# A change to a kernel

A Trainium2 kernel in raw Bass. Each change is traced through the code before it is run; then its result is given, and at the end why.

## The inputs

From the reference program:

~~~python
D_MODEL = 1024
BATCH = 1
SEQ = 256
DEPTH = 4
N_MIXERS = 3
Q_BLOCK = 128
RMS_EPS = 1e-6
SB_HEADS = 16
SB_HEAD_DIM = D_MODEL // SB_HEADS
S5_GROUP = 16
S5_GROUPS = D_MODEL // S5_GROUP
S5_STATE = 64
S5_DT_MIN = 1e-3
S5_DT_MAX = 1e-1
MLA_HEADS = 16
MLA_NOPE = 64
MLA_ROPE = 32
MLA_V = 64
MLA_Q_RANK = 384
MLA_KV_RANK = 256
ROPE_THETA = 10000.0
D_FF = 2816
N_EXPERTS = 8
TOP_K = 2
D_FF_EXPERT = 1408
N_SB = (DEPTH + 2) // 3
N_S5 = (DEPTH + 1) // 3
N_MLA = DEPTH // 3
N_DENSE = (DEPTH + 1) // 2
N_MOE = DEPTH // 2
kernel_name = 'hybrid_stickbreak_s5_mla_moe_trunk'
~~~

The reference program's inputs, by name, type and shape:

~~~text
x: float32 [1, 256, 1024]
norm_mix: float32 [4, 1024]
norm_ffn: float32 [4, 1024]
final_norm: float32 [1024]
sb_w_qkv: float32 [2, 1024, 3072]
sb_w_o: float32 [2, 1024, 1024]
s5_lambda_re: float32 [1, 64, 64]
s5_lambda_im: float32 [1, 64, 64]
s5_log_dt: float32 [1, 64]
s5_b_re: float32 [1, 64, 64, 16]
s5_b_im: float32 [1, 64, 64, 16]
s5_c_re: float32 [1, 64, 16, 64]
s5_c_im: float32 [1, 64, 16, 64]
s5_d: float32 [1, 1024]
s5_w_glu: float32 [1, 1024, 2048]
mla_w_in: float32 [1, 1024, 672]
mla_q_norm: float32 [1, 384]
mla_w_q_b: float32 [1, 384, 1536]
mla_kv_norm: float32 [1, 256]
mla_w_kv_b: float32 [1, 256, 2048]
mla_w_o: float32 [1, 1024, 1024]
ffn_w_gate_up: float32 [2, 1024, 5632]
ffn_w_down: float32 [2, 2816, 1024]
moe_w_router: float32 [2, 1024, 8]
moe_b_router: float32 [2, 8]
moe_w_gate_up: float32 [2, 8, 1024, 2816]
moe_w_down: float32 [2, 8, 1408, 1024]
~~~

## The kernel

This version passes the check below. Parts that the changes do not touch are left out, as marked.

~~~python
from contextlib import ExitStack
import numpy as np
import concourse.bass as bass
from concourse import mybir
F32 = mybir.dt.float32
F32R = mybir.dt.float32r
U32 = mybir.dt.uint32
I32 = mybir.dt.int32
ALU = mybir.AluOpType
ACT = mybir.ActivationFunctionType
AX = mybir.AxisListType
P = 128
D = 1024
L = 256
TT = L // P
KC = D // P
# ... lines 17 to 31 left out
C_ID, C_POW, C_TRI, C_ONE, C_CAUSAL, C_IOTA, C_LOWER, C_ONES, C_COS, C_SIN, C_SEL = (
# ... lines 33 to 75 left out
        both = (w + P) // 2
# ... lines 77 to 88 left out
def weight_pieces():
    pieces = []
    base = {}
# ... lines 92 to 102 left out
    def mark(name):
        base[name] = len(pieces)
# ... lines 105 to 119 left out
    mark("s5")
# ... lines 121 to 132 left out
    return pieces, base
# ... lines 134 to 139 left out
    for p0, (name, ix, r0, nr, c0, nc_) in enumerate(pieces):
# ... lines 141 to 143 left out
def hybrid_trunk(nc, consts, gain_cols, w_all, x_in, norm_mix, norm_ffn, final_norm, lam_re_in, lam_im_in,
                 log_dt_in, s5_bc, s5_skip, mla_q_norm, mla_kv_norm, w_router,
                 b_router, moe_w_gate_up, moe_w_down, out):
    pieces, base = weight_pieces()
    DCOLS = widths(D)
    GU_D, GU_E = widths(FF), widths(FE)
# ... lines 150 to 152 left out
    with ExitStack() as ctx:
# ... lines 154 to 159 left out
        PS = ctx.enter_context(nc.psum_tensor("PS", [P, 8, 512], F32))
# ... lines 161 to 170 left out
        stat = sb("stat", [P, 4, 4])
# ... lines 172 to 177 left out
        ident = cst[:, C_ID:C_ID + P]
# ... lines 179 to 206 left out
        s5m = stage(("hTf", [P, KC, L], F32), ("mm", [P, 2, 2, L], F32), ("vv_", [P, 2, L], F32), ("zz", [P, 2, L], F32),
# ... lines 208 to 211 left out
        s5g = s5m
# ... lines 213 to 249 left out
        gain_in = sem("gain_in")
# ... lines 251 to 254 left out
        nrm_sq, nrm_ms, nrm_rs, nrm_h = sem("nrm_sq"), sem("nrm_ms"), sem("nrm_rs"), sem("nrm_h")
        nrm_tp, nrm_hi, nrm_lo = sem("nrm_tp"), sem("nrm_hi"), sem("nrm_lo")
# ... lines 257 to 269 left out
        TAB0 = base["s5"] + RAW - 1
# ... lines 271 to 277 left out
        def load_piece(sp, p0, de=0):
            if TAB0 <= p0 < base["moe0"]:
# ... lines 280 to 286 left out
        def split_hi(act, p0, de=0):
            if p0 >= NP:
                return
            n = psize(p0)
            act.wait_ge(raw_in[p0 % RAW], 16 * (p0 // RAW + 1 + (KC // RAW if p0 >= TAB0 else 0))
                        + 16 * (MOE_PIECES // RAW) * de)
            if p0 >= SPL:
                act.wait_ge(w_used, p0 - SPL + 1 + MOE_PIECES * de)
            act.activation(whi[p0 % SPL][:, 0:n], raw[p0 % RAW][:, 0:n], ACT.Copy).then_inc(hi_done, 1)
        def split_lo(dve, p0, de=0):
            if p0 >= NP:
                return
            n = psize(p0)
            dve.wait_ge(hi_done, p0 + 1 + MOE_PIECES * de)
            dve.tensor_tensor(wlo[p0 % SPL][:, 0:n], raw[p0 % RAW][:, 0:n],
                              whi[p0 % SPL][:, 0:n].bitcast(F32), ALU.subtract).then_inc(lo_done, 1)
        FIRST = psize(0) // 2
        def split_first_hi(act):
            act.wait_ge(raw_in[0], 16)
            act.activation(whi[0][:, 0:FIRST], raw[0][:, 0:FIRST], ACT.Copy).then_inc(first_hi, 1)
            act.activation(whi[0][:, FIRST:2 * FIRST], raw[0][:, FIRST:2 * FIRST], ACT.Copy).then_inc(hi_done, 1)
# ... lines 308 to 314 left out
        def piece_ready(pe, p0, de=0):
# ... lines 316 to 322 left out
        def sp_program(sp):
# ... lines 324 to 327 left out
            for p0 in range(base["s5"] + RAW - 1):
# ... lines 329 to 331 left out
                if p0 == base["sb0"] + 8 + SPL + RAW:
                    s5_taps_load(sp, 0)
                    s5_powers_load(sp, 0)
                if p0 == base["sb0"] + 9 + SPL + RAW:
                    s5_taps_store(sp, 0)
                    s5_taps_load(sp, 1)
                    s5_powers_store(sp, 0)
                    s5_powers_load(sp, 1)
                for c in range(1, KC):
                    if p0 == base["dense0"] + ND["g", c] + SPL + RAW:
                        s5_powers_store(sp, c)
                        if c + 1 < KC:
                            s5_powers_load(sp, c + 1)
# ... lines 345 to 352 stand in the diff
            moe_loads(sp, 0)
            for p0 in range(base["mla"], base["moe1"]):
                load_piece(sp, p0)
            moe_loads(sp, 1)
            for t in range(TT):
                sp.wait_ge(nrm_h, TT * WHOLE[8] + t + 1)
                sp.dma_start(out[0].rearrange("(t p) d -> t p d", p=P)[t], h[:, t, :]).then_inc(out_s, 16)
            sp.wait_ge(out_s, 16 * TT)
        def moe_loads(sp, m):
            b = base[f"moe{m}"]
            with sp.Fori(0, NE) as e:
                for s in range(MOE_PIECES):
                    load_piece(sp, b + s, e)
        def x_ready(eng, n, t):
            if n == 0:
                eng.wait_ge(x_in_s[t], 16)
            else:
                eng.wait_ge(x_up, TT * (n - 1) + t + 1)
        STAGES = ["sb0", "dense0", "s5", "moe0", "mla", "dense1", "sb1", "moe1"]
        def held_back(n, count):
# ... lines 373 to 379 stand in the diff
        CHUNK_AT = {0: ((0, 0), (1, 0), (2, 0), (3, 0), (7, 0), (4, 0), (5, 0), (6, 0)),
                    1: AFTER_PROJ, 5: AFTER_PROJ,
                    4: ((4, 0), (5, 0), (6, 0), (7, 0), (2, 0), (3, 0), (4, 1), (5, 1)),
                    6: ((0, 0), (1, 0), (2, 0), (3, 0), (0, 1), (1, 1), (2, 1), (3, 1))}
        CHUNK_AT.update({3: ((4, 0), (5, 0), (6, 0), (7, 0), (4, 1), (5, 1), (6, 1), (7, 1)),
                         7: ((6, 0), (7, 0), (4, 0), (1, 0), (0, 0), (2, 0), (3, 0), (5, 0))})
        JUNK, MOST = mo["yg"], 6 * P
        def chunk(n, k):
            bank, half = CHUNK_AT[n][k]
            return PS[:, bank, half * L:half * L + L]
        def gain_of(n, k):
            return gain_t[:, n * KC + k:n * KC + k + 1]
        def turn_x(pe, n, ks):
            for k in ks:
                bank, half = CHUNK_AT[n][k]
                if half:
                    k0 = CHUNK_AT[n].index((bank, 0))
# ... lines 397 to 400 left out
                    else:
                        pe.wait_ge(nrm_hi, HI0[n] + k0 // 2 + 1)
                for t in range(TT):
                    i = pe.transpose(PS[:, bank, half * L + t * P:half * L + (t + 1) * P],
                                     x[:, t, k * P:(k + 1) * P], ident)
                i.then_inc(nrm_tp, 1)
        def rows_sq(act, n):
            for t in range(TT):
                x_ready(act, n, t)
                act.activation(h[:, t, :], x[:, t, :], ACT.Square, accum_out=stat[:, 0, t:t + 1])\
                    .then_inc(nrm_sq, 1)
        def sq_most(act, n, t):
            act.activation(JUNK[:, t, 0:MOST], x[:, t, 0:MOST], ACT.Square, accum_out=stat[:, 3, t:t + 1]).then_inc(nrm_sq, 1)
        def sq_last(act, n, t, c0=MOST):
            x_ready(act, n, t)
            act.activation(JUNK[:, t, c0:D], x[:, t, c0:D], ACT.Square, accum_out=stat[:, 0, t:t + 1]).then_inc(nrm_sq, 1)
        def xT_act(act, n, ks):
            for k in ks:
                act.wait_ge(nrm_tp, TP0[n] + k + 1)
                act.activation(xT[:, k, :], chunk(n, k), ACT.Copy).then_inc(nrm_hi, 1)
        def xT_dve(dve, n, ks):
            for k in ks:
                dve.wait_ge(nrm_tp, TP0[n] + k + 1)
                dve.tensor_copy(xT[:, k, :], chunk(n, k)).then_inc(nrm_lo, 1)
        def rows_hi(act, n, t):
            act.wait_ge(nrm_rs, TT * n + t + 1)
            act.activation(mo["hh"][:, t, :], x[:, t, :], ACT.Copy, scale=stat[:, 2, t:t + 1]).then_inc(m_hi, 1)
        def rows_lo(dve, n, t):
            dve.wait_ge(m_hi, TT * (n // 4) + t + 1)
            dve.scalar_tensor_tensor(out=mo["hl"][:, t, :], in0=x[:, t, :], scalar=stat[:, 2, t:t + 1],
                                     in1=mo["hh"][:, t, :].bitcast(F32), op0=ALU.mult, op1=ALU.subtract).then_inc(m_lo, 1)
        def norm_act(act, n):
            if n in ROUTED:
# ... lines 434 to 441 left out
                for p0 in held_back(n, 1 if n == 3 else 2):
                    split_hi(act, p0)
                return
            if n not in WHOLE:
                if n == 0:
                    act.wait_ge(cols_in, 16)
                for k in range(KC):
                    act.wait_ge(nrm_tp, TP0[n] + k + 1)
                    act.activation(hT_hi[:, k, :], chunk(n, k), ACT.Copy, scale=gain_of(n, k)).then_inc(nrm_hi, 1)
                if n == 0:
                    split_first_hi(act)
                if n == 6:
                    split_hi(act, base["sb1"] + 1)
                rows_sq(act, n)
# ... lines 456 to 472 stand in the diff
        def mean_most(dve, ts):
            CHAIN_V[0] += 1
            dve.tensor_scalar(stat[:, 1, ts], stat[:, 3, ts], 1.0 / D, EPS, ALU.mult, ALU.add).then_inc(chain_v, 1)
            dve.wait_ge(chain_v, CHAIN_V[0])
        def mean_last(dve, t):
            dve.scalar_tensor_tensor(out=stat[:, 1, t:t + 1], in0=stat[:, 0, t:t + 1], scalar=1.0 / D,
                                     in1=stat[:, 1, t:t + 1], op0=ALU.mult, op1=ALU.add).then_inc(nrm_ms, 1)
        def norm_dve(dve, n):
            if n in ROUTED:
                xT_dve(dve, n, (5, 7) if n == 3 else (7,))
                dve.wait_ge(nrm_sq, SQ0[n] + SQS[n])
                mean_last(dve, 1)
                return
            if n not in WHOLE:
                for k in range(KC):
                    dve.wait_ge(nrm_hi, HI0[n] + k + 1)
                    dve.scalar_tensor_tensor(out=hT_lo[:, k, :], in0=chunk(n, k), scalar=gain_of(n, k),
                                             in1=hT_hi[:, k, :].bitcast(F32), op0=ALU.mult, op1=ALU.subtract)\
                        .then_inc(nrm_lo, 1)
                if n == 0:
                    split_first_lo(dve)
                mean_sq(dve, n)
                if n in (0, 6):
                    for t in range(TT):
                        dve.wait_ge(nrm_rs, TT * n + t + 1)
                        dve.tensor_scalar(RS_DIAG[:, t, :], ident, stat[:, 2, t:t + 1], None, ALU.mult)\
# ... lines 499 to 504 stand in the diff
                dve.wait_ge(nrm_rs, TT * n + t + 1)
                if t == 0:
                    dve.wait_ge(gain_in, 16 * (WHOLE[n] + 1))
                dve.scalar_tensor_tensor(out=h[:, t, :], in0=x[:, t, :], scalar=stat[:, 2, t:t + 1],
                                         in1=gain[:], op0=ALU.mult, op1=ALU.mult).then_inc(nrm_h, 1)
            for p0 in held_back(n, 2):
                split_lo(dve, p0)
        def norm_pool(pool, n):
            if n == 0:
                pool.wait_ge(cst_in, 16)
            for t in range(TT):
                pool.wait_ge(nrm_ms, TT * n + t + 1)
                pool.tensor_tensor(stat[:, 2, t:t + 1], stat[:, 1, t:t + 1], cst[:, C_POW:C_POW + 1],
                                   ALU.pow).then_inc(nrm_rs, 1)
        def gain_after_sb(pool, a, n):
            pool.wait_ge(at_q, PAIRS * (a + 1))
            pool.wait_ge(at_k, PAIRS * (a + 1))
            pool.dma_start(gain[:], gain_src(n)).then_inc(gain_in, 16)
        def keep_warm(pe, bank, count):
            for _ in range(count):
                pe.matmul(PS[:, bank, :], ident, cst[:, C_IOTA:C_IOTA + 512], start=True, stop=True,
                          skip_group_check=True)
        WARM_BANK = (None, 7, 0, 4, 0, 7, 0, 7, None)
        def norm_pe(pe, n):
            if n == 0:
                pe.wait_ge(cst_in, 16)
                for t in range(TT):
                    pe.wait_ge(x_in_s[t], 16)
                    for k in range(KC):
                        bank = CHUNK_AT[0][k][0]
                        i = pe.transpose(PS[:, bank, t * P:(t + 1) * P], x[:, t, k * P:(k + 1) * P], ident)
                        if t == TT - 1:
                            i.then_inc(nrm_tp, 1)
                return
            if n == 4:
                keep_warm(pe, WARM_BANK[n], 1)
                for t in range(TT):
# ... lines 542 to 548 stand in the diff
                    o = (k % 2) * L + t * P
# ... lines 550 to 556 stand in the diff
            for t in range(TT):
                x_ready(pe, n, t)
            turn_x(pe, n, range(KC))
        def proj_pe(pe, b0, ready, n):
            for i, (c0, w) in enumerate(DCOLS):
                p = b0 + i
                piece_ready(pe, p)
                wp = wpiece(p, KC, w)
# ... lines 565 to 571 left out
        def proj_dve(dve, b0, between=None):
            for i, (c0, w) in enumerate(DCOLS):
# ... lines 574 to 578 left out
                if i < len(DCOLS) - 2:
                    split_lo(dve, b0 + i + SPL)
                    if between:
                        between()
# ... lines 583 to 598 left out
        def routed_proj_dve(dve, b0):
# ... lines 600 to 607 left out
            dve.tensor_scalar(stat[:, 1, 0:1], stat[:, 0, 0:1], 1.0 / D, EPS, ALU.mult, ALU.add).then_inc(nrm_ms, 1)
# ... lines 609 to 618 left out
        def routed_proj_act(act, b0):
            sq_last(act, 7, 0, 0)
            rows_hi(act, 7, 0)
            split_hi(act, b0 + SPL)
            act.wait_ge(x_most, 2)
            sq_most(act, 7, 1)
        def proj_act(act, b0):
            for i in range(len(DCOLS) - 1):
                split_hi(act, b0 + i + SPL)
# ... lines 628 to 674 left out
        def sb_pe(pe, a, n):
            b0 = base[f"sb{a}"]
# ... lines 677 to 753 left out
            for i in range(PAIRS + 2):
                if i < PAIRS:
                    scores(i)
                if i == 1:
                    keep_warm(pe, 7, 2)
# ... lines 759 to 767 left out
        def sb_act(act, a, n):
            b0 = base[f"sb{a}"]
            for i, (c0, w) in enumerate(DCOLS):
                split_hi(act, b0 + i + SPL)
            for i in range(3):
                split_hi(act, b0 + 3 + i + SPL)
            act.wait_ge(nrm_rs, TT * (n + 1))
            for i, (c0, w) in enumerate(DCOLS):
                act.wait_ge(w_used, b0 + 6 + i + 1)
                split_hi(act, b0 + 6 + i + SPL)
                act.activation(VV[:, 0, c0:c0 + w], PS[:, (2 * i) % 4, 0:w], ACT.Copy, scale=stat[:, 2, 0:1])\
# ... lines 779 to 782 left out
            for i in range(PAIRS + 2):
                if i < PAIRS:
# ... lines 785 to 788 left out
                    act.activation(z, z, ACT.Exp, scale=-1.0).then_inc(at_self, 1)
# ... lines 790 to 800 left out
                if i >= 2:
                    k = i - 2
                    act.wait_ge(at_pv, PAIRS * a + k + 1)
                    act.activation(hT_hi[:, k, :], PS[:, 6 + k % 2, 0:L], ACT.Copy).then_inc(at_oh, 1)
# ... lines 805 to 808 left out
        def sb_dve(dve, a, n):
            b0 = base[f"sb{a}"]
# ... lines 811 to 816 left out
            for i, (c0, w) in enumerate(DCOLS):
# ... lines 818 to 822 left out
                split_lo(dve, b0 + i + SPL)
            for i, (c0, w) in enumerate(DCOLS):
# ... lines 825 to 828 left out
                split_lo(dve, b0 + 3 + i + SPL)
            for i, (c0, w) in enumerate(DCOLS):
                dve.wait_ge(w_used, b0 + 6 + i + 1)
                dve.tensor_scalar(VV[:, 1, c0:c0 + w], PS[:, (2 * i + 1) % 4, 0:w], stat[:, 2, 1:2], None, ALU.mult)\
                    .then_inc(at_vd, 1)
                split_lo(dve, b0 + 6 + i + SPL)
# ... lines 835 to 851 left out
            if a == 0:
                s5_taps_dve(dve, 0)
# ... lines 854 to 856 left out
        def sb_pool(pool, a, n):
            def strict(t):
                for j in range(2):
                    v = t[:, j, :].rearrange("p (c q) -> p c q", q=P)[:, 0:3:2, :]
                    last = pool.affine_select(out=v, in_=v, compare_op=ALU.is_gt, fill=0.0, base=0,
# ... lines 862 to 872 left out
        JD = len(GU_D)
# ... lines 874 to 876 left out
        ND, NX = numbered(JD), numbered(len(GU_E))
        def turn_at(j):
            return (4 if j == 1 else 2) * 512
        def dense_pe(pe, f, n):
            b0 = base[f"dense{f}"]
# ... lines 882 to 897 left out
            def last_down(i, half):
                p, kc = b0 + ND["d", i], GU_D[i][1] // P
                if half == 0:
                    piece_ready(pe, p)
                    pe.wait_ge(f_lo, JD * f + i + 1)
                wp = wpiece(p, kc, D)
                for t in range(TT):
                    for c in range(kc):
                        s = slice(c * L + t * P, c * L + (t + 1) * P)
                        last = split3(pe, PS[:, 4 + 2 * t + half, :], (AHI[i % 2][:, s], ALO[i % 2][:, s]),
                                      at(wp, slice(None), c, slice(half * 512, half * 512 + 512)),
                                      False, i == JD - 1 and c == kc - 1)
                    if i == JD - 1 and (half, t) != (1, TT - 1):
# ... lines 911 to 913 left out
            for j in range(JD + 2):
                if j < JD:
                    if j >= 1:
                        pe.wait_ge(f_silu, JD * f + j)
                    gate_or_up("g", j)
                if j == JD:
                    last_down(JD - 2, 0)
                if 1 <= j <= JD:
                    pe.wait_ge(f_mul, JD * f + j)
                    for c in range(GU_D[j - 1][1] // P):
                        for t in range(TT):
                            o = turn_at(j) + c * L + t * P
                            last = pe.transpose(psf[:, o:o + P], ff["act"][:, t, c * P:(c + 1) * P], ident)
                    last.then_inc(f_tp, 1)
                if j == JD:
                    last_down(JD - 2, 1)
                elif j == JD + 1:
                    last_down(JD - 1, 0)
                    last_down(JD - 1, 1)
                elif 2 <= j:
# ... lines 934 to 936 left out
                    pe.wait_ge(f_lo, JD * f + i + 1)
# ... lines 938 to 946 left out
                if j < JD:
                    if j >= 2:
                        pe.wait_ge(f_lo, JD * f + j)
                    gate_or_up("u", j)
        def dense_act(act, f, n):
            b0 = base[f"dense{f}"]
            for j in range(JD + 2):
                if j < JD:
                    p, w = b0 + ND["g", j], GU_D[j][1]
                    act.wait_ge(w_used, p + 1)
                    if j >= 1:
                        act.wait_ge(f_mul, JD * f + j)
                    else:
                        act.wait_ge(nrm_rs, TT * (n + 1))
                    for t in range(TT):
                        i = act.activation(ff["sg"][:, t, 0:w], PS[:, t, 0:w], ACT.Silu, scale=stat[:, 2, t:t + 1])
                    i.then_inc(f_silu, 1)
                    split_hi(act, p + SPL)
                if 1 <= j <= JD:
                    m = GU_D[j - 1][1] // P * L
                    act.wait_ge(f_tp, JD * f + j)
                    act.activation(AHI[(j - 1) % 2][:, 0:m], psf[:, turn_at(j):turn_at(j) + m], ACT.Copy)\
                        .then_inc(f_hi, 1)
                if 2 <= j < JD:
                    split_hi(act, b0 + ND["d", j - 2] + SPL)
                if j < JD - 1:
                    split_hi(act, b0 + ND["u", j] + SPL)
                elif j == JD:
                    split_hi(act, b0 + ND["u", JD - 1] + SPL)
        def dense_dve(dve, f, n):
            b0 = base[f"dense{f}"]
            def low_part(j):
                m = GU_D[j][1] // P * L
                dve.wait_ge(f_hi, JD * f + j + 1)
                dve.tensor_tensor(ALO[j % 2][:, 0:m], psf[:, turn_at(j + 1):turn_at(j + 1) + m],
                                  AHI[j % 2][:, 0:m].bitcast(F32), ALU.subtract).then_inc(f_lo, 1)
            for j in range(JD):
                if f == 0 and j >= 2:
                    s5_taps_dve(dve, j - 1)
                if j >= 1:
                    low_part(j - 1)
                split_lo(dve, b0 + ND["g", j] + SPL)
                if f == 0 and j >= 1:
                    s5_powers_dve(dve, j)
                if j >= 2:
                    split_lo(dve, b0 + ND["d", j - 2] + SPL)
                p, w = b0 + ND["u", j], GU_D[j][1]
                dve.wait_ge(w_used, p + 1)
                dve.wait_ge(f_silu, JD * f + j + 1)
                for t in range(TT):
                    i = dve.scalar_tensor_tensor(out=ff["act"][:, t, 0:w], in0=PS[:, 2 + t, 0:w],
                                                 scalar=stat[:, 2, t:t + 1], in1=ff["sg"][:, t, 0:w],
                                                 op0=ALU.mult, op1=ALU.mult)
                i.then_inc(f_mul, 1)
                if j < JD - 1:
# ... lines 1002 to 1009 stand in the diff
                    if (half, t) == (1, TT - 1):
                        dve.wait_ge(w_used, b0 + 3 * JD)
                    else:
                        dve.wait_ge(f_down, 3 * f + 2 * half + t + 1)
                    i = dve.tensor_tensor(x[:, t, c], x[:, t, c], PS[:, 4 + 2 * t + half, :], ALU.add)
                    if half == 1:
                        i.then_inc(x_up, 1)
# ... lines 1017 to 1020 left out
        s5_gw, s5_ww, s5_cn = sem("s5_gw"), sem("s5_ww"), sem("s5_cn")
# ... lines 1022 to 1101 left out
        def s5_setup_act2(act):
# ... lines 1103 to 1108 left out
            act.activation(row(CO), row(ABS), ACT.Sin, scale=-1.0, bias=cst[0:ST, C_POW + 2:C_POW + 3]).then_inc(s5_a, 1)
        def s5_par_pe(pe):
            pe.wait_ge(s5_rows, 1)
            for q, src in enumerate((MAG, CO, SI, F_RE, F_IM)):
                last = pe.transpose(PS[:, 6, q * ST:(q + 1) * ST], row(src), ident[0:ST, 0:ST])
            last.then_inc(s5_parT, 1)
        def s5_par_act(act):
            act.wait_ge(s5_parT, 1)
            act.activation(s5_par[:].rearrange("p a t -> p (a t)"), PS[:, 6, 0:5 * ST], ACT.Copy)\
# ... lines 1118 to 1175 left out
        def s5_tables_pool(pool):
# ... lines 1177 to 1219 left out
            pool.memset(s5m["decay"][:, :, :, 0:1], 0.0)
            pool.memset(s5m["kb"][:], 0.0)
            glink(pool, pool.memset(s5m["xx"][:], 0.0))
            for c in range(2):
                s5_decay_pool(pool, c).then_inc(s5_dec, 1)
        def s5_decay_pool(pool, c):
            m = s5_par[:, 0, 4 * c:4 * c + 4].rearrange("p (t a) -> p t a", a=1).to_broadcast([P, 4, L // 4 - 1])
            return pool.tensor_copy(s5m["decay"][:, c % 2, :, 1:], m)
# ... lines 1228 to 1231 left out
        def s5_powers_dve(dve, c):
# ... lines 1233 to 1242 left out
            else:
                dve.wait_ge(s5_gw, 16 * c)
# ... lines 1245 to 1248 left out
            pr, pi = (pa[:, 4 * c:4 * c + 4, q, :].rearrange("p r (i a) -> p r i a", a=1).to_broadcast(shape)
                      for q in range(2))
            dve.tensor_copy(o[:, :, :, 0, :], cn_)
            dve.tensor_tensor(o[:, :, 0, 1:5, :], cr, pr, ALU.mult)
            link(dve.tensor_tensor(tmp, ci, pi, ALU.mult))
            dve.tensor_tensor(o[:, :, 1, 1:5, :], cr, pi, ALU.mult)
            link(dve.tensor_tensor(o[:, :, 0, 1:5, :], o[:, :, 0, 1:5, :], tmp, ALU.subtract))
# ... lines 1256 to 1262 stand in the diff
                ins.then_inc(chain_v, 1)
                dve.wait_ge(chain_v, k[0])
            o = ff["g_out"][:, T_W].rearrange("p (n q s) -> p n q s", n=4, q=2)
            tmp, af = ff["g_tmp"][:].rearrange("p (n s) -> p n s", n=4), ff["t_af"]
            bt = ff["t_bt"][:, 0:256].rearrange("p (q a s) -> p q a s", q=2, a=1)
            dve.wait_ge(s5_af, 80 * (c + 1))
            if c >= 1:
                dve.wait_ge(s5_ww, 16 * c)
                dve.wait_ge(s5_gp, c + 1)
# ... lines 1272 to 1279 stand in the diff
        def s5_pe(pe):
            hTf, xx, kb = s5m["hTf"], s5m["xx"], s5m["kb"]
# ... lines 1282 to 1290 stand in the diff
                    for j in range(4):
                        for r in range(4):
                            v = slice(32 * r, 32 * r + 32)
                            last = pe.matmul(PS[:, r, 64 * q:64 * q + 64], w[v, 3 - j, q, :], u[v, :, j],
                                             start=(j == 0), stop=(j == 3), skip_group_check=True)
                last.then_inc(s5_in, 1)
            def kernels(c):
                if c >= 1:
                    pe.wait_ge(s5_ke, c)
                g, b = tab_g(c), tab_b(c)
                for q in range(2):
                    for r in range(4):
                        last = pe.matmul(PS[32 * r:32 * r + 32, 6, 0:P], b[:, r, q, :],
                                         g[:, r, q, 0:4, :].rearrange("p i o -> p (i o)"), start=(q == 0), stop=(q == 1),
                                         skip_group_check=True)
                last.then_inc(s5_k, 1)
            def within(c):
                pe.wait_ge(s5_ke, c + 1)
                pe.wait_ge(s5_dd, c + 1)
                if c >= 2:
                    pe.wait_ge(s5_ge, c - 1)
                o, u = PS[:, 5 + 2 * (c % 2), 0:L], hTf[:, c, :]
                pe.matmul(o, s5m["dd"][:, c % 2, :], u, start=True, stop=False, skip_group_check=True)
                for d in range(4):
                    last = pe.matmul(by4(o)[:, :, d:4], kb[:, c % 2, d, :], by4(u)[:, :, 0:4 - d], start=False,
                                     stop=False, skip_group_check=True)
                last.then_inc(s5_cv, 1)
            def outputs(c):
                pe.wait_ge(s5_x, c + 1)
# ... lines 1320 to 1335 left out
            b0 = base["s5"]
# ... lines 1337 to 1356 left out
        def s5_act(act):
            act.wait_ge(s5_rd, 32)
            act.wait_ge(s5_dec, 2)
            act.wait_ge(s5_gw, 16 * KC)
            act.wait_ge(s5_ww, 16 * KC)
            for i in range(KC + 2):
                if i >= 2:
# ... lines 1364 to 1367 left out
                    act.activation(s5m["yt"][:, k % 2, :], PS[:, 5 + 2 * (k % 2), 0:L], ACT.Gelu_apprx_tanh)\
                        .then_inc(s5_ge, 1)
                    act.wait_ge(s5_ge, k + 1)
                    act.activation(hT_hi[:, k, :], s5m["yt"][:, k % 2, :], ACT.Copy).then_inc(s5_yh, 1)
                if i < KC:
                    if i >= 2:
                        act.wait_ge(s5_cv, i - 1)
                    act.activation(s5m["dd"][:, i % 2, :], ident, ACT.Copy, scale=dT[:, i:i + 1]).then_inc(s5_dd, 1)
                    act.wait_ge(s5_k, i + 1)
                    for r in range(4):
                        v = slice(32 * r, 32 * r + 32)
# ... lines 1379 to 1384 stand in the diff
                    act.wait_ge(x_most, 1)
                    for t in range(TT):
                        sq_most(act, 3, t)
                split_hi(act, b0 + 2 * i + SPL)
                if i >= 1:
                    act.wait_ge(s5_pr, i)
                if i == 2:
                    act.wait_ge(p_half, 1)
# ... lines 1393 to 1401 left out
                split_hi(act, b0 + 2 * i + 1 + SPL)
        def s5_dve(dve):
            vk = [CHAIN_V[0]]
            def mark(ins):
                vk[0] += 1
                ins.then_inc(chain_v, 1)
                return vk[0]
            def low(k):
                dve.wait_ge(s5_yh, k + 1)
                dve.tensor_tensor(hT_lo[:, k, :], s5m["yt"][:, k % 2, :], hT_hi[:, k, :].bitcast(F32), ALU.subtract)\
# ... lines 1412 to 1419 stand in the diff
                for q in range(2):
                    e = PS[:, 0:4, 64 * q:64 * q + 64].rearrange("p (a r) k -> p a r k", a=1).to_broadcast([P, 2, 4, 64])
                    last = dve.tensor_tensor(mm[:, q].rearrange("p a (r k) -> p a r k", r=4), e, rot, ALU.mult)
                last.then_inc(s5_m, 1)
                dve.wait_ge(s5_m, c + 1)
                n = mark(dve.tensor_tensor(vv[:, 0, :], mm[:, 0, 0, :], mm[:, 1, 1, :], ALU.subtract))
                n2 = mark(dve.tensor_tensor(vv[:, 1, :], mm[:, 0, 1, :], mm[:, 1, 0, :], ALU.add))
                d = decay[:, c % 2].rearrange("p t k -> p (t k)")
                dve.wait_ge(s5_dec, c + 1)
# ... lines 1429 to 1434 stand in the diff
                    n = mark(dve.tensor_tensor(pp[:, q], zq, tab_r(c), ALU.mult))
                if c >= 2:
                    dve.wait_ge(s5_o, c - 1)
                dve.wait_ge(chain_v, n)
                now, then = slice(1, 64), slice(0, 63)
# ... lines 1440 to 1445 stand in the diff
                low(k)
            def link(ins):
                dve.wait_ge(chain_v, mark(ins))
            b0 = base["s5"]
            for i, (c0, w) in enumerate(DCOLS):
                if i == 2:
                    break
                split_lo(dve, b0 + 2 * i + SPL)
# ... lines 1454 to 1465 left out
                split_lo(dve, b0 + 2 * i + 1 + SPL)
# ... lines 1467 to 1491 left out
            for r in range(4):
                src = afd[4 * c + r:4 * c + r + 1].rearrange("a q s -> a (q s)")
                sp.dma_start(ff["t_af"][32 * r:32 * r + 32].rearrange("p n q s -> p (n q s)"),
                             src.to_broadcast([32, 8 * P])).then_inc(s5_af, 16)
        def s5_powers_store(sp, c):
            sp.wait_ge(s5_gp, c + 1)
            sp.dma_start(tabs[c, :, T_G], ff["g_out"][:, T_G]).then_inc(s5_gw, 16)
# ... lines 1499 to 1506 stand in the diff
                if c < RAW:
                    sp.wait_ge(lo_done, base["s5"] + c)
                else:
                    sp.wait_ge(s5_o, c - RAW + 1)
                sp.dma_start(table(c)[:], tabs[c]).then_inc(raw_in[(TAB0 + c) % RAW], 16)
        m_ge, m_ovf = sem("m_ge"), sem("m_ovf")
        m_pe, m_dve = sem("m_pe"), sem("m_dve")
# ... lines 1514 to 1541 left out
        def moe_split(m, e, s):
            b = base[f"moe{m}"]
            return (b + MOE_PIECES * e + s, 0) if type(e) is int else (b + s, e)
        def moe_pe(pe, m, n):
# ... lines 1546 to 1551 left out
            for k in range(KC):
                if k % 2:
                    pe.wait_ge(nrm_lo, LO0[n] + k // 2 + 1)
                else:
                    pe.wait_ge(nrm_hi, HI0[n] + k // 2 + 1)
# ... lines 1557 to 1565 left out
            keep_warm(pe, 0, 2)
# ... lines 1567 to 1574 left out
            keep_warm(pe, 0, 1)
# ... lines 1576 to 1600 left out
            def expert(e, first, last_e, par):
# ... lines 1602 to 1614 left out
                def turn(j):
# ... lines 1616 to 1618 left out
                    for c in range(GU_E[j][1] // P):
                        last = pe.transpose(PS[:, 3, c * P:(c + 1) * P], mo["mact"][:, c * P:(c + 1) * P], ident)
                    last.then_inc(ex.tp, 1)
                def down(j, between=None):
# ... lines 1623 to 1632 left out
                    for half in range(2):
                        if half == 1 and between is not None:
                            turn(between)
# ... lines 1636 to 1645 left out
                if last_e:
                    pe.wait_ge(ex.yhi, g)
                    for t in range(TT):
                        last = pe.transpose(PS[:, 5, t * P:(t + 1) * P], mo["pick"][:, t, 1, :].bitcast(F32), ident)
# ... lines 1650 to 1671 left out
        def moe_act(act, m, n):
            act.wait_ge(m_dve, 3 * m + 2)
            act.activation(mo["gw"][:, :, 1:2], mo["gw"][:, :, 0:1], ACT.Exp).then_inc(m_ge, 1)
            def pair_hi(e, banks):
                for q, bank in enumerate(banks):
                    act.wait_ge(ex.gr, 2 * (NE * m + e) + q + 1)
                    for i in range(2):
                        act.activation(hT_hi[:, 2 * q + i, :], PS[:, bank, i * L:(i + 1) * L], ACT.Copy,
                                       scale=gain_of(n, 2 * q + i)).then_inc(ex.ghi, 1)
            def expert(e, first, last_e, par):
                g = NE * m + e
                def sp_(kind, j):
                    p, de = moe_split(m, e, NX[kind, j])
                    split_hi(act, p + SPL, de)
# ... lines 1686 to 1688 left out
                for j in range(JE + 1):
# ... lines 1690 to 1696 left out
                    if j == 0:
                        sp_("u", 0)
                        if last_e:
                            act.wait_ge(ex.pt, 2 * m + 1)
                            act.activation(mo["put"][:].rearrange("p t s -> p (t s)"), PS[:, 5, 0:L], ACT.Copy)\
# ... lines 1702 to 1705 left out
                    act.activation(MHI[(j - 1) % 2][:, 0:wm], PS[:, 3, 0:wm], ACT.Copy).then_inc(ex.ahi, 1)
# ... lines 1707 to 1714 left out
                if last_e:
                    act.wait_ge(ex.pt, 2 * m + 2)
                    act.activation(mo["yhi"][:, 0:512], PS[:, 4, :], ACT.Copy).then_inc(ex.put, 1)
                used("d", JE - 1)
                if last_e:
                    act.activation(mo["yhi"][:, 512:1024], PS[:, 5, :], ACT.Copy).then_inc(ex.yhi, 1)
                else:
                    if not first:
                        act.wait_ge(ex.stored, 16 * ((NE - 1) * m + e))
                    act.activation(mo["ysb"][:], psf[:, 2048:3072], ACT.Copy).then_inc(ex.yhi, 1)
# ... lines 1725 to 1734 left out
        def moe_dve(dve, m, n):
# ... lines 1736 to 1746 left out
            dve.wait_ge(nrm_rs, TT * (n + 1))
            dve.wait_ge(m_wr, 32 * (m + 1))
            dve.wait_ge(m_pe, 3 * m + 2)
            for t in range(TT):
                i = dve.scalar_tensor_tensor(out=lg[:, t, :], in0=PS[:, 2, t * NE:(t + 1) * NE], scalar=stat[:, 2, t:t + 1],
# ... lines 1752 to 1832 left out
            def pair_lo(e, banks):
                g = NE * m + e
                for q, bank in enumerate(banks):
                    dve.wait_ge(ex.ghi, 4 * g + 2 * q + 2)
                    for k in (2 * q, 2 * q + 1):
                        dve.scalar_tensor_tensor(out=hT_lo[:, k, :], in0=PS[:, bank, (k % 2) * L:(k % 2 + 1) * L],
                                                 scalar=gain_of(n, k), in1=hT_hi[:, k, :].bitcast(F32),
                                                 op0=ALU.mult, op1=ALU.subtract).then_inc(ex.glo, 1)
            def expert(e, first, last_e, par):
                g = NE * m + e
                def sp_(kind, j):
                    p, de = moe_split(m, e, NX[kind, j])
                    split_lo(dve, p + SPL, de)
# ... lines 1846 to 1889 left out
            held = list(held_back(n, 2 if n == 3 else 3))
            split_lo(dve, held[0])
            pair_lo(0, FIRST_BANKS)
            for p0 in held[1:]:
                split_lo(dve, p0)
# ... lines 1895 to 1902 left out
                expert(2 * pair + 1, False, False, 1)
            expert(NE - 2, False, False, 0)
            expert(NE - 1, False, True, 1)
            xadd()
            CHAIN_V[0] = mk[0]
            dve.wait_ge(ex.xa, 4 * (m + 1))
            rest_dve(dve, m)
            for t in range(TT):
# ... lines 1911 to 1917 stand in the diff
                pool.wait_ge(m_dve, 3)
            pool.dma_start(wr[:, :, 0:NE], w_router[m].rearrange("(k p) e -> p k e", p=P)).then_inc(m_wr, 16)
            pool.dma_start(rb, b_router[m].rearrange("(a e) -> a e", a=1).to_broadcast([P, NE])).then_inc(m_wr, 16)
        def router_weigh(pool, m, n):
            pool.wait_ge(cols_in, 16)
            pool.wait_ge(m_wr, 32 * (m + 1))
            g = gain_t[:, n * KC:(n + 1) * KC].rearrange("p (k a) -> p k a", a=1).to_broadcast([P, KC, NE])
            pool.tensor_tensor(wr[:, :, 0:NE], wr[:, :, 0:NE], g, ALU.mult).then_inc(m_wg, 1)
# ... lines 1926 to 1954 left out
        def rest_pe(pe, m):
            r = rest[m]
            with pe.If(tokens_left(pe, m)):
                pe.wait_ge(ex.xa, 4 * (m + 1))
                with pe.Fori(0, NE) as e:
# ... lines 1960 to 1967 left out
                    for t in range(TT):
                        last = pe.transpose(PS[:, 5, t * P:(t + 1) * P], ov["opick"][:, t, :], ident)
# ... lines 1970 to 2067 left out
        def mla_pe(pe):
            b0 = base["mla"]
# ... lines 2070 to 2080 left out
            keep_warm(pe, 6, 4)
            pe.wait_ge(l_cn, 1)
            for t in range(TT):
                for c in range(CN // P):
                    o = 2048 + c * L + t * P
                    pe.transpose(psf[:, o:o + P], cn[:, t, c * P:(c + 1) * P], ident)
                last = pe.transpose(PS[0:QH, 7, t * P:(t + 1) * P], cn[:, t, CN + ROPE - QH:CN + ROPE], ident)
            last.then_inc(l_tp, 1)
            keep_warm(pe, 0, 5)
            pe.wait_ge(l_lo, 1)
            for i in range(2):
# ... lines 2092 to 2132 left out
                for j in range(HG):
                    for t in range(TT):
                        last = pe.transpose(PS[0:QH, 4 + j // 2, (j % 2) * L + t * P:(j % 2) * L + (t + 1) * P],
                                            qt[:, t, j * QH:(j + 1) * QH], ident)
                    if j % 2:
                        last.then_inc(l_qt, 1)
            def scores(i):
                if i == 0:
                    keep_warm(pe, 2, 3)
# ... lines 2142 to 2150 left out
                pe.matmul(s[:, 0:P], ident, causal, start=False, stop=True, skip_group_check=True)
                pe.matmul(s[:, L:L + P], ident, causal, start=False, stop=True, skip_group_check=True)\
                    .then_inc(l_s, 1)
            def turn(i):
# ... lines 2155 to 2157 left out
                for c in range(3):
                    last = pe.transpose(PS[:, 4 + i % 2, c * P:(c + 1) * P], ml[f"pb{i % 4}"][:, c * P:(c + 1) * P], ident)
# ... lines 2160 to 2170 left out
            def turn_out(g):
# ... lines 2172 to 2174 left out
                for c in range(2):
                    for t in range(TT):
                        last = pe.transpose(PS[:, 3, c * L + t * P:c * L + (t + 1) * P],
                                            ml["ot"][:, g % 2, t, c * P:(c + 1) * P], ident)
# ... lines 2179 to 2190 left out
        def mla_act(act):
            b0 = base["mla"]
            act.wait_ge(nrm_sq, SQ0[5])
            for q, w in enumerate((QR, KVR)):
# ... lines 2195 to 2198 left out
                split_hi(act, b0 + q + SPL)
            act.wait_ge(l_tp, 1)
            for k0, k1 in ((0, 2), (2, 4), (4, 5)):
                act.activation(hT_hi[:, k0:k1, :].rearrange("p k l -> p (k l)"), psf[:, 2048 + k0 * L:2048 + k1 * L], ACT.Copy)\
                    .then_inc(l_hi, 1)
            kr = PS[NOPE:QH, 7, 0:L].rearrange("p (a l) -> p a l", a=1).to_broadcast([ROPE, HG, L])
            act.activation(kTm[NOPE:QH, 0:HG, :], kr, ACT.Copy).then_inc(l_kr, 1)
            for i in range(2):
# ... lines 2207 to 2209 left out
                act.activation(qt[:, 0, :].rearrange("p (a n) -> p a n", a=2), PS[:, 0:2, 0:384], ACT.Copy)\
                    .then_inc(l_qa, 1)
                split_hi(act, b0 + 2 + 2 * i + SPL)
                act.wait_ge(l_kn, i + 1)
                for j in range(0, 4, 2):
                    act.activation(kTm[0:NOPE, HG * i + 2 * j:HG * i + 2 * j + 2, :],
                                   PS[0:NOPE, 4 + j, :].rearrange("p (a l) -> p a l", a=2), ACT.Copy).then_inc(l_ke, 1)
                act.wait_ge(w_used, b0 + 4 + 2 * i)
                act.activation(vm[:, 0, 512 * i:512 * i + 512], PS[:, 0, :], ACT.Copy).then_inc(l_va, 1)
                split_hi(act, b0 + 3 + 2 * i + SPL)
                for j in range(0, 4, 2):
                    act.wait_ge(l_qt, 4 * i + j + 1)
                    act.activation(qTm[:, HG * i + 2 * j:HG * i + 2 * j + 2, :],
                                   PS[0:QH, 4 + j, :].rearrange("p (a l) -> p a l", a=2), ACT.Copy).then_inc(l_qe, 1)
            for i in range(HEADS + 5):
                if i < HEADS:
# ... lines 2226 to 2229 left out
                    for t, (c, w) in enumerate(((0, P), (P, L))):
                        ins = act.activation(pb[:, c:c + w], PS[:, i % 3, c:c + w], ACT.Exp,
                                             bias=ml["nm"][:, i % 4, t:t + 1], scale=MLA_SCALE,
# ... lines 2233 to 2237 left out
        def out_hi(act, g):
            act.wait_ge(l_ot, g + 1)
            act.activation(hT_hi[:, 2 * g:2 * g + 2, :].rearrange("p k l -> p (k l)"), PS[:, 3, :], ACT.Copy)\
                .then_inc(l_oh, 1)
        def mla_dve(dve):
            b0 = base["mla"]
# ... lines 2244 to 2249 left out
            dve.wait_ge(nrm_rs, TT * 5)
            dve.tensor_scalar(stat[:, 3, 0:2], stat[:, 1, 0:2], EPS, None, ALU.mult)
            cos_rs, sin_rs = (rt[:, o:o + 32].rearrange("p (t f) -> p t f", t=TT) for o in (128, 160))
            for t in range(TT):
                dve.tensor_scalar(cos_rs[:, t, :], cosv[:, t, :], stat[:, 2, t:t + 1], None, ALU.mult)
                i = dve.tensor_scalar(sin_rs[:, t, :], sinv[:, t, :], stat[:, 2, t:t + 1], None, ALU.mult)
            link(i)
            for q, w in enumerate((QR, KVR)):
                dve.wait_ge(l_sq, 2 * q + 2)
                dve.scalar_tensor_tensor(out=st[:, 4 + 2 * q:6 + 2 * q], in0=st[:, 2 * q:2 * q + 2], scalar=1.0 / w,
                                         in1=stat[:, 3, 0:2], op0=ALU.mult, op1=ALU.add).then_inc(l_ms, 1)
# ... lines 2261 to 2275 left out
            split_lo(dve, b0 + SPL)
            split_lo(dve, b0 + 1 + SPL)
# ... lines 2278 to 2290 left out
            for i in range(2):
# ... lines 2292 to 2302 left out
                split_lo(dve, b0 + 2 + 2 * i + SPL)
# ... lines 2304 to 2309 left out
                split_lo(dve, b0 + 3 + 2 * i + SPL)
# ... lines 2311 to 2357 left out
        def _(act):
            norm_act(act, 0)
            for p0 in range(1, SPL):
                split_hi(act, p0)
# ... lines 2362 to 2380 left out
        def _(dve):
            norm_dve(dve, 0)
            for p0 in range(1, SPL):
                split_lo(dve, p0)
# ... lines 2385 to 2462 left out
~~~

## The check

Each version is built for the chip and then run in the instruction-level simulator with its race detector on. The run must end, and the outputs must be finite and agree with the reference within bounds. A version can fail by a data race, a semaphore race, a deadlock, NaN or inf, wrong values, a read of memory that it has not written, or a refusal by the build. The simulator fills memory that was never written with NaN and refuses most reads of bytes that still belong to an earlier tile. The race detector takes semaphore waits and drains, with what follows from them, as order. Queue order serves between TensorE's matmuls and transposes, except in the row-tile case below; on another engine it does not order a compute instruction's write after an earlier compute instruction's read, whatever the distance. It also counts as data races, when nothing orders them, two engines on one PSUM bank and 32-partition quadrant, reads included; two matmuls from different row tiles of one tiling mode into one bank and quadrant; and two Pool instructions in which different Q7 cores both read or both write the same 16 partitions, the cores being counted from each operand's start partition. A wait on an engine's compute instruction covers its earlier compute instructions. Most reads of SBUF or PSUM bytes last written under another tensor's name are refused, padding included.

## Change 1, to the kernel above

~~~diff
--- before.py
+++ after.py
@@ -345,8 +345,9 @@
                     if p0 == base["dense0"] + ND["u", c] + SPL + RAW:
                         s5_taps_store(sp, c)
                         s5_taps_load(sp, c + 1)
+            s5_loads(sp, range(2))
             s5_taps_store(sp, KC - 1)
-            s5_loads(sp)
+            s5_loads(sp, range(2, KC))
             for p0 in range(base["s5"] + RAW - 1, base["moe0"]):
                 load_piece(sp, p0)
             sp.wait_ge(s5_o, KC)
@@ -373,7 +374,7 @@
             return range(base[STAGES[n]] + SPL - count, base[STAGES[n]] + SPL) if 1 <= n < 8 else ()
         WHOLE = {2: 0, 8: 1}
         ROUTED = (3, 7)
-        TURNS, HIS, LOS, SQS = ([8, 8, 4, 8, 8, 8, 8, 8], [8, 8, 4, 4, 8, 8, 8, 4], [8, 8, 0, 4, 8, 8, 8, 4],
+        TURNS, HIS, LOS, SQS = ([8, 8, 4, 8, 8, 8, 8, 8], [8, 8, 8, 4, 8, 8, 8, 4], [8, 8, 0, 4, 8, 8, 8, 4],
                                 [2, 2, 2, 4, 2, 2, 2, 3, 2])
         TP0, HI0, LO0, SQ0 = ([sum(c[:n]) for n in range(9)] for c in (TURNS, HIS, LOS, SQS))
         AFTER_PROJ = ((6, 0), (7, 0), (2, 0), (3, 0), (4, 0), (5, 0), (6, 1), (7, 1))
@@ -456,17 +457,20 @@
                 for p0 in held_back(n, 1):
                     split_hi(act, p0)
                 return
+            if n == 2:
+                split_hi(act, base["s5"] + 1)
             rows_sq(act, n)
-            for p0 in held_back(n, 2):
-                split_hi(act, p0)
             if n == 8:
                 return
-            for j in range(4):
-                act.wait_ge(nrm_tp, TP0[n] + j + 1)
-                act.activation(s5m["hTf"][:, 2 * j:2 * j + 2, :].rearrange("p k l -> p (k l)"), PS[:, j, :],
-                               ACT.Copy).then_inc(nrm_hi, 1)
-        def mean_sq(dve, n):
             for t in range(TT):
+                act.wait_ge(nrm_rs, TT * n + t + 1)
+                act.activation(h[:, t, :], x[:, t, :], ACT.Copy, scale=stat[:, 2, t:t + 1]).then_inc(nrm_h, 1)
+            for k in range(KC):
+                act.wait_ge(nrm_tp, TP0[n] + k // 2 + 1)
+                act.activation(s5m["hTf"][:, k, :], PS[:, k // 2, (k % 2) * L:(k % 2 + 1) * L], ACT.Copy,
+                               scale=gain_of(n, k)).then_inc(nrm_hi, 1)
+        def mean_sq(dve, n, ts=range(TT)):
+            for t in ts:
                 dve.wait_ge(nrm_sq, SQ0[n] + t + 1)
                 dve.tensor_scalar(stat[:, 1, t:t + 1], stat[:, 0, t:t + 1], 1.0 / D, EPS, ALU.mult, ALU.add)\
                     .then_inc(nrm_ms, 1)
@@ -499,6 +503,10 @@
                             .then_inc(rs_diag, 1)
                 for p0 in held_back(n, 2):
                     split_lo(dve, p0)
+                return
+            if n == 2:
+                s5_taps_dve(dve, JD - 1, lambda t: mean_sq(dve, n, (t,)))
+                split_lo(dve, base["s5"] + 1)
                 return
             mean_sq(dve, n)
             for t in range(TT):
@@ -542,7 +550,7 @@
                     x_ready(pe, n, t)
                 turn_x(pe, n, range(KC))
                 return
-            keep_warm(pe, WARM_BANK[n], 4)
+            keep_warm(pe, WARM_BANK[n], 3)
             for t in range(TT):
                 pe.wait_ge(nrm_h, TT * WHOLE[n] + t + 1)
                 for k in range(KC):
@@ -550,7 +558,6 @@
                     i = pe.transpose(PS[:, k // 2, o:o + P], h[:, t, k * P:(k + 1) * P], ident)
                     if t == TT - 1 and k % 2:
                         i.then_inc(nrm_tp, 1)
-            keep_warm(pe, 7, 2)
         def hT_ready(pe, n, k=KC - 1):
             pe.wait_ge(nrm_lo, LO0[n] + k + 1)
         def late_turns(pe, n):
@@ -1002,8 +1009,6 @@
                     split_lo(dve, p + SPL)
             low_part(JD - 1)
             split_lo(dve, b0 + ND["u", JD - 1] + SPL)
-            if f == 0:
-                s5_taps_dve(dve, JD - 1)
             for half in range(2):
                 c = slice(half * 512, half * 512 + 512)
                 for t in range(TT):
@@ -1256,7 +1261,7 @@
             link(dve.tensor_tensor(tmp, ci, pr, ALU.mult))
             dve.tensor_tensor(o[:, :, 1, 1:5, :], o[:, :, 1, 1:5, :], tmp, ALU.add).then_inc(s5_gp, 1)
             CHAIN_V[0] = k[0]
-        def s5_taps_dve(dve, c):
+        def s5_taps_dve(dve, c, between=None):
             k = [CHAIN_V[0]]
             def link(ins):
                 k[0] += 1
@@ -1272,8 +1277,12 @@
             b0, b1 = (bt[:, q].to_broadcast([P, 4, P]) for q in range(2))
             dve.tensor_tensor(o[:, :, 0], af[:, :, 0], b0, ALU.mult)
             link(dve.tensor_tensor(tmp, af[:, :, 1], b1, ALU.mult))
+            if between:
+                between(0)
             dve.tensor_tensor(o[:, :, 1], af[:, :, 1], b0, ALU.mult)
             link(dve.tensor_tensor(o[:, :, 0], o[:, :, 0], tmp, ALU.add))
+            if between:
+                between(1)
             link(dve.tensor_tensor(tmp, af[:, :, 0], b1, ALU.mult))
             CHAIN_V[0] = k[0]
             dve.tensor_tensor(o[:, :, 1], o[:, :, 1], tmp, ALU.subtract).then_inc(s5_gd, 1)
@@ -1282,9 +1291,8 @@
             by4 = lambda a: a.rearrange("p (k i) -> p k i", i=4)
             def inputs(c):
                 table_in(pe, c)
-                if c == 0:
-                    pe.wait_ge(nrm_hi, HI0[2] + 4)
-                else:
+                pe.wait_ge(nrm_hi, HI0[2] + c + 1)
+                if c:
                     pe.wait_ge(s5_m, c)
                 w, u = tab_w(c), by4(hTf[:, c, :])
                 for q in range(2):
@@ -1379,6 +1387,8 @@
                         last = act.activation(s5m["kb"][v, i % 2, :, v], PS[v, 6, 0:P].rearrange("p (d o) -> p d o", d=4),
                                               ACT.Copy)
                     last.then_inc(s5_ke, 1)
+                    if i == 0:
+                        split_hi(act, base["s5"] + 2)
             b0 = base["s5"]
             for i, (c0, w) in enumerate(DCOLS):
                 if i == 2:
@@ -1412,8 +1422,6 @@
                     .then_inc(s5_yl, 1)
             mm, vv, zz, pp, xx, decay = (s5m[k] for k in ("mm", "vv_", "zz", "pp", "xx", "decay"))
             k3 = lambda a: a.rearrange("p (r k) -> p r k", r=4)
-            dve.wait_ge(s5_gw, 16 * KC)
-            dve.wait_ge(s5_ww, 16 * KC)
             for c in range(KC):
                 rot = tab_r(c).rearrange("p a (r k) -> p a r k", r=4)
                 dve.wait_ge(s5_in, c + 1)
@@ -1429,6 +1437,9 @@
                 for q, ready in enumerate((n, n2)):
                     dve.wait_ge(chain_v, ready)
                     z = mark(dve.tensor_tensor_scan(zz[:, q, :], d, vv[:, q, :], 0.0, ALU.mult, ALU.add))
+                if c == 0:
+                    dve.wait_ge(s5_gw, 16 * KC)
+                    dve.wait_ge(s5_ww, 16 * KC)
                 for q in range(2):
                     dve.wait_ge(chain_v, z - 1 + q)
                     zq = zz[:, q, :].rearrange("p (a l) -> p a l", a=1).to_broadcast([P, 2, L])
@@ -1440,6 +1451,8 @@
                 dve.tensor_tensor(xx[:, c % 2, 0, :, now], k3(pp[:, 0, 0, :])[:, :, then], k3(pp[:, 1, 1, :])[:, :, then], ALU.add)
                 dve.tensor_tensor(xx[:, c % 2, 1, :, now], k3(pp[:, 1, 0, :])[:, :, then], k3(pp[:, 0, 1, :])[:, :, then],
                                   ALU.subtract).then_inc(s5_x, 1)
+                if c == 0:
+                    split_lo(dve, base["s5"] + 2)
                 if c >= 3:
                     low(c - 3)
             for k in range(KC - 3, KC):
@@ -1499,8 +1512,8 @@
         def s5_taps_store(sp, c):
             sp.wait_ge(s5_gd, c + 1)
             sp.dma_start(tabs[c, :, T_W], ff["g_out"][:, T_W]).then_inc(s5_ww, 16)
-        def s5_loads(sp):
-            for c in range(KC):
+        def s5_loads(sp, cs):
+            for c in cs:
                 sp.wait_ge(s5_tw[c % 2], 16 * (c // 2 + 1))
                 sp.wait_ge(s5_gw, 16 * (c + 1))
                 sp.wait_ge(s5_ww, 16 * (c + 1))
@@ -1911,7 +1924,7 @@
                 dve.sem_inc(x_up, 1)
         def router_load(pool, m):
             if m == 0:
-                pool.wait_ge(nrm_h, TT)
+                pool.wait_ge(gain_in, 16)
                 glink(pool, pool.memset(wr, 0.0))
             else:
                 pool.wait_ge(m_pe, 3)
~~~

### Trace

1. The hunks in order.
 - SP: table loads 0 and 1 move before `s5_taps_store(sp, KC - 1)`, and loads 2 to 7 stay after it.
 - `HIS[2]` goes from 4 to 8.
 - `norm_act(2)`: `split_hi` of piece s5+1 comes first. ACT now writes the scaled rows to `h`, then evacuates PSUM banks 0 to 3 into `hTf` in 8 instructions with a gain scale.
 - `mean_sq` takes `ts`.
 - `norm_dve(2)`: taps for chunk 7 with the means between, then `split_lo` of s5+1.
 - `norm_pe`: warm count 3, and the trailing bank-7 warm-up is gone.
 - `dense_dve`: taps 7 removed.
 - `s5_taps_dve` gets `between`.
 - `inputs(c)`: waits for `nrm_hi` at `HI0[2] + c + 1`.
 - `s5_act` and `s5_dve` split piece s5+2 inside chunk 0.
 - The DVE waits on `s5_gw` and `s5_ww` move after the scans of chunk 0.
 - `s5_loads` takes `cs`.
 - `router_load(0)` waits for `gain_in` instead of `nrm_h`.

2. SP order. Do loads 0 and 1 starve store 7? They need `lo_done` at base s5 and base s5 + 1. The dense stage still ends with `split_lo(dve, b0 + ND["u", JD - 1] + SPL)` before the x updates. The old held range was two pieces ending at s5+SPL-1, and the new code names s5+1 and s5+2, so SPL is 3 and s5+0 belongs to the dense stage. The printed `s5_gw` and `s5_ww` waits are 16 and 32, from stores already issued. Each tap store is followed by a DVE `s5_ww` wait before `g_out` is rewritten, so no two tap stores share the semaphore in flight. The producer of `s5_tw` is left out.

3. Loads 2 to 7. Load 2 needs `lo_done` s5+2, given by `norm_dve(2)` after the taps. Load 3 needs s5+3, given by the split after chunk 0's `xx`. Chunk 0 on DVE needs `s5_in` 1 and both stores at 128. Store 7 needs `s5_gd` 8 and precedes loads 2 and 3 on SP. Table 0 is already loaded, so no printed cycle forms. Load 4 waits for `s5_o` 1, as before.

4. Split counters. Is `hi_done` still in piece order? ACT does s5+1 in the norm, s5+2 after the first kernel evacuation, then continues with `b0 + 2*i + SPL` = s5+3. DVE does the same sequence. The `w_used` thresholds for s5+1 and s5+2 are s5-1 and s5, both within the finished dense pieces. The counts agree.

5. Row scaling on ACT. `rows_sq` writes `h[:, t]` as junk with `nrm_sq`; DVE waits for it, writes the mean, Pool raises `nrm_rs`, and ACT waits for `nrm_rs` before rewriting `h[:, t]`. That chain orders the write after write. PE waits `nrm_h` 1 and 2 before its transposes. At n = 8 the first `nrm_h` value needed is 3, and two increments came from n = 2, so the totals hold. `mean_sq` raises `nrm_ms`, not `chain_v`, so the chain count in the taps is unchanged.

6. Taps overlap. Two tap instructions remain after mean 1, so they can run beside ACT's `hTf` writes and Pool's later work. Whether `g_tmp`, `t_af` or `g_out` shares bytes with `hTf`, `mm`, `vv_` or `zz` is decided in left-out stage lines, so this is not judged. The same holds for `wr` against `gain`.

7. PSUM evacuation in the norm. PE transposes chunk k into bank k//2, columns (k%2)*256 onwards. ACT waits `TP0 + k//2 + 1`, that is 1, 1, 2, 2, 3, 3, 4, 4, and reads the 8 halves. Contents are chunks 0 and 1 in bank 0, 2 and 3 in bank 1, 4 and 5 in bank 2, 6 and 7 in bank 3. PE finishes a bank before ACT reads it, so up to here the banks are apart.

8. Is `inputs(c)` still ordered after those reads? Formerly `inputs(0)` had `pe.wait_ge(nrm_hi, HI0[2] + 4)`, where 4 was the entire evacuation. Now c = 0 waits for `HI0[2] + 1`: only chunk 0 has left PSUM. The SBUF operand `hTf[:, 0, :]` is indeed ready. The outputs are `PS[:, r, 64 * q:64 * q + 64]` for r = 0 to 3, so for q = 0, j = 0 the first four matmuls write columns 0 to 63 of banks 0, 1, 2 and 3.

9. State at that moment: ACT is reading chunk 1 from bank 0 columns 256 to 511, and has yet to read chunk 2 at bank 1 columns 0 to 255, chunk 4 at bank 2 and chunk 6 at bank 3. PE's second matmul overwrites bank 1 columns 0 to 63 while chunk 2 is still needed. The Trainium skill's PSUM page states that a TensorE write and a ScalarE read in one bank and quadrant collide even at disjoint columns, so bank 0 is a conflict as well.

10. Does another wait close it? `table_in(pe, 0)` precedes it with its body left out; its natural source is `raw_in` for table 0, raised by an SP DMA. That load depends on `lo_done`, `s5_tw`, `s5_gw` and `s5_ww`, none of which follows ACT's chunks 1 to 7. The early load of hunk 1 makes table 0 available during the norm, so the window is real. `kernels(0)`, if placed ahead, has no wait on ACT. The first printed ACT signals after the evacuation are `s5_dd` and `s5_ke`, consumed by `within(0)` and `kernels(1)`; neither is a wait inside `inputs(0)`. Middle trip c = 4: its `s5_m` 4 wait follows `s5_gw`-gated DVE work and `nrm_hi` 5, but c = 0 has already written. The last trip, c = 7, waits for 8, which is too late to protect anything.

11. Remaining places. Removing `keep_warm(pe, 7, 2)` takes away writes only. The later `HI0` offsets follow the table, since `inputs` and the MoE waits use `HI0[n]`. The pow and scale operands lie in SBUF and are legal for their engines.

12. Ranking: the unordered PE writes to banks 0 to 3 against ACT's pending reads of chunks 1 to 7 come first. They hold on every schedule as far as ordering goes, and also threaten values. The overlaps of step 6 are only possible. The forecast is a data race on PSUM at `inputs(0)`, with doubt left only for a wait in the unseen `table_in` or at the start of the PE loop.

Verdict before the run: it fails with a data race (chance of passing: 12 in 100).

### Result

The version failed with a data race.

~~~text
PsumBankConflict: PSUM bank conflict (core 0): PE WRITE(PS) and the earlier Activation READ(PS) both use PSUM bank 0, partitions 0-31, and nothing orders them: the earlier instruction is Activation instruction #138 and engine PE is only synchronized with Activation instructions through #137.
Prior Instruction I-913 : ACT Activation wait:S[nrm_tp]>=17 out=[dt.float32@hTf_set+256:[[2048, 128], [1, 256]]] in=[dt.float32@PS_set+256:[[4096, 128], [1, 256]], 0, dt.float32@gain_t_set+17:[[64, 128], [1, 1]], 0] func=ActivationFunctionType.Copy  update:S[nrm_hi]++1
Current Instruction I-7922 :  PE Matmult wait:S[nrm_hi]>=17 out=[dt.float32@PS_set:[[4096, 128], [1, 64]]] in=[dt.float32@hTf_set:[[2048, 32], [4, 64]], dt.float32@raw3_set+2048:[[3072, 32], [1, 128]]] start_tensor_calc=True stop_tensor_calc=False tile_size=(32, 128) tile_position=(0, 0) 
~~~

## Trying a fix

Steps 8 to 10 found it: `inputs(0)` waits for `nrm_hi` 17, raised by instruction #137, while #138 still reads `PS` bank 0 from offset 256. Since `inputs` writes banks 0 to 3, it needs the whole evacuation, `HI0[2] + KC`, or 24.

~~~diff
--- before.py
+++ after.py
@@ -1292,5 +1292,5 @@
             def inputs(c):
                 table_in(pe, c)
-                pe.wait_ge(nrm_hi, HI0[2] + c + 1)
+                pe.wait_ge(nrm_hi, HI0[2] + KC)
                 if c:
                     pe.wait_ge(s5_m, c)
~~~

With 24 reached, all eight ACT reads of banks 0 to 3 precede the first `inputs(0)` matmul. ACT's evacuation needs only `nrm_tp` and `nrm_rs`, which come before the s5 matmuls, so the stronger wait adds no cycle, and no counter changes. The remaining doubt is a hidden overlap in the left-out stage lines: the chunk 7 taps now run beside the writes of `hTf`, and the moved `s5_gw` and `s5_ww` waits leave `mm`, `vv` and `zz` unguarded against the table stores. Chance of passing: 80 in 100.

The patched version passed the check.

The pass confirms that count 24 orders `inputs(0)` after the evacuation; it was not run on a chip. The patch cures the fault and gives up the overlap of `inputs(0)` with the later evacuations. "needs only `nrm_tp` and `nrm_rs`" is false: `split_hi` and `rows_sq`, ahead of it in `norm_act`, also wait on `raw_in`, `w_used` and `x_up`. The moved DVE waits leave uncovered only chunk 0's work up to and including its scans.

## Why change 1 failed

The deciding rule is in the check and in the Trainium skill's PSUM page: a TensorE write and a ScalarE read in one bank and quadrant collide even at disjoint columns. Before the change, `inputs(0)` waited for `HI0[2] + 4`, the entire evacuation of four instructions. A chip would be harmed when they overlap: error 1004 and wrong data. Pending chunks 2, 4 and 6 could also be overwritten outright (not run).

The trace in hindsight. The forecast was right, and by the real cause. Steps 8 and 9 decided it, and step 9 foresaw the very pair of accesses that the detector reported.

Step 10 left `table_in` open; the message settles that nothing in it orders PE after that read by ACT. Step 3's load 4 at `s5_o` 1 takes `RAW` as 4, whose definition is left out. Step 6 rested on left-out stage lines; the patched version keeps that tap overlap and the `router_load` wait, and the simulator's detector accepted both, which says nothing about a chip.

To carry over. When one wait for a whole PSUM evacuation becomes a wait per chunk, check the banks the waiting instructions write as well as the SBUF chunk they read: the writes must be ordered after the read of every chunk still pending in those banks and quadrants, and one wait that covers all those reads is enough.
